# A change to a kernel

A Trainium2 kernel in raw Bass. Each change is traced through the code before it is run; then its result is given, and at the end why.

## The inputs

From the reference program:

~~~python
D_MODEL = 1024
BATCH = 1
SEQ = 1024
DEPTH = 1
N_MIXERS = 3
RMS_EPS = 1e-6
BLOCK = 128
NEG = -1e30
SWA_HEAD_DIM = 64
SWA_HEADS = D_MODEL // SWA_HEAD_DIM
SWA_KV_HEADS = SWA_HEADS // 8
SWA_GROUP = SWA_HEADS // SWA_KV_HEADS
WINDOW = 128
SB_HEAD_DIM = 64
SB_HEADS = D_MODEL // SB_HEAD_DIM
RET_QK_DIM = 256
RET_HEADS = D_MODEL // RET_QK_DIM
RET_V_DIM = 2 * RET_QK_DIM
D_FF = 4 * D_MODEL
N_A = len(range(0, DEPTH, N_MIXERS))
N_B = len(range(1, DEPTH, N_MIXERS))
N_C = len(range(2, DEPTH, N_MIXERS))
GRID_W = 64
CTX_LEN = 256
MLA_HEADS = 8
QK_NOPE = 64
QK_ROPE = 32
QK_DIM = QK_NOPE + QK_ROPE
V_DIM = 64
Q_LORA = 384
KV_LORA = 256
ROPE_THETA = 10000.0
Q_BLOCK = 128
F_GROUPS = 4
F_GROUP_DIM = 128
D_F = F_GROUPS * F_GROUP_DIM
OFF_Q = 0
OFF_KV = OFF_Q + Q_LORA
OFF_KPE = OFF_KV + KV_LORA
OFF_F = OFF_KPE + QK_ROPE
OFF_GA = OFF_F + D_F
OFF_GB = OFF_GA + D_MODEL
N_IN = OFF_GB + D_MODEL
N_EXPERTS = 16
D_EXPERT = 512
CAPACITY_FACTOR = 2
EPS = 1e-6
def setup_inputs(seed=0):
    out = dict(first_inputs(seed))
    for name, value in second_inputs(seed + 1).items():
        if name != "x":
            out[name + "_2"] = value
    return out
def setup_inputs(seed=0):
    import zlib
    import numpy as np
    out = dict(_drawn_inputs(seed))
    spreads = {}
    factors = {'attn_norm': 5.4,
     'mlp_norm': 3.021,
     'final_norm': 2.885,
     'swa_sinks': 2.858,
     'ctx_2': 8.0,
     'c_ctx_2': 8.0,
     'b_mod_2': 4.457,
     'norm1_g_2': 8.0,
     'q_a_norm_g_2': 8.0,
     'kv_a_norm_g_2': 8.0,
     'w_q_up_2': 4.603,
     'q_norm_g_2': 8.0,
     'k_norm_g_2': 8.0,
     'norm2_g_2': 8.0}
    for name, (base, spread) in spreads.items():
        noise = np.random.default_rng([zlib.crc32(name.encode()), seed]).standard_normal(out[name].shape)
        drawn = base * np.exp(spread * noise) if base else spread * noise
        out[name] = __import__('jax').numpy.asarray(drawn.astype(out[name].dtype))
    for name, factor in factors.items():
        out[name] = (out[name] * factor).astype(out[name].dtype)
    return out
~~~

## The kernel

This version passes the check below. Parts that the changes do not touch are left out, as marked.

~~~python
import itertools
from contextlib import ExitStack
import numpy as np
import concourse.bass as bass
from concourse import mybir
F32 = mybir.dt.float32
F32R = mybir.dt.float32r
U32 = mybir.dt.uint32
ALU = mybir.AluOpType
ACT = mybir.ActivationFunctionType
AX = mybir.AxisListType
P = 128
# ... lines 13 to 16 left out
KB = 1024
MLA_SCALE = 96.0 ** -0.5
O_CONST = 0
O_RING = 7 * KB
N_RAW, N_HL = 3, 4
O_HL = O_RING + N_RAW * 4 * KB
O_X = O_HL + N_HL * 8 * KB
O_U = O_X + 32 * KB
O_V = O_U + 64 * KB
# ... lines 26 to 29 left out
    def wait_ge(self, sem, value):
        if self.met.get(id(sem), 0) < value:
            self.met[id(sem)] = value
            self.e.wait_ge(sem, value)
class Steps:
    def __init__(self, sem):
        self.sem, self.value, self.taken = sem, {}, 0
    def plan(self, *steps):
        for s in steps:
            assert s not in self.value, s
            self.value[s] = len(self.value) + 1
# ... lines 41 to 44 left out
    def one(self, *step):
        self.taken += 1
        assert self.value[step] == self.taken, (step, self.value[step], self.taken)
        return self.sem, 1
class Loads:
    def __init__(self, sem):
        self.sem = sem
    def at(self, n):
        return self.sem, 16 * n
class Stage:
    def __init__(self, sem, name, pool=True):
        self.pe, self.act, self.dve = (Steps(sem(f"{name}_{e}")) for e in ("products", "act", "dve"))
        self.pool = Steps(sem(f"{name}_pool")) if pool else None
# ... lines 58 to 61 left out
def f(ap):
    return ap.bitcast(F32)
# ... lines 64 to 67 left out
def _program(nc, A, out, ctx):
    def sem(name):
        return ctx.enter_context(nc.semaphore(name))
    base = (nc.sbuf_base + 31) // 32 * 32
    ctx.enter_context(nc.sbuf_tensor("arena", [P, ARENA // 4], F32))
    psum = ctx.enter_context(nc.psum_tensor("psum", [P, 8, 512], F32))
    def at(name, shape, off, dt=F32):
        return nc.alloc_sbuf_tensor_at(name, [P] + list(shape), dt, offset=base + off)
    def pair(name, shape, off_hi, off_lo):
        return at(name + "_hi", shape, off_hi, F32R), at(name + "_lo", shape, off_lo, F32R)
    def bank(b, lo=0, hi=512):
        return psum[:, b, lo:hi]
    def two(b, c0=0, c1=1024):
        return psum[:, b:b + 2, :].rearrange("p b n -> p (b n)")[:, c0:c1]
    def half(i):
        return slice(512 * i, 512 * i + 512)
    ident = at("ident", [128], O_CONST)
    ones = at("ones", [128], O_CONST + 512)
    vec = at("vec", [128], O_CONST + 1024)
# ... lines 87 to 90 left out
    small = at("small", [128], O_CONST + 5120)
    st = at("st", [4, 16], O_CONST + 5632)
# ... lines 93 to 98 left out
    EPSV = vec[:, 112:113]
    INV1024, INV384, INV256 = vec[:, 113:114], vec[:, 114:115], vec[:, 115:116]
    INV_EPS, EPSEPS = vec[:, 117:119], vec[:, 119:120]
    GQD, GKD, GQK = vec[:, 124:125], vec[:, 125:126], vec[:, 126:127]
    consts, vec_in = Loads(sem("consts_in")), Loads(sem("vec_in"))
    def ident_rows(n):
        return ident[:, None, :].to_broadcast([P, n, P])
    def by_block(v, n):
        return v.unsqueeze(2).to_broadcast([P, n, P])
    turn = [0]
    def next_banks(n=1, but=()):
        b = turn[0]
        while b + n > 8 or set(but) & set(range(b, b + n)):
            b = (b + 1) % 8
        turn[0] = (b + n) % 8
        return b
    emptied = {}
    def claim(pe, b, n=1):
        for i in range(b, b + n):
            for mark in emptied.pop(i, ()):
                pe.wait_ge(*mark)
    def hand_over(b, n, *marks):
        for i in range(b, b + n):
            emptied[i] = marks
# ... lines 123 to 143 left out
    slot_freed, slot_loads, place_last = {}, {}, {}
# ... lines 145 to 180 left out
        src, (hi, lo) = x.src, w_hl[x.place]
# ... lines 182 to 185 left out
    def make_hi(act, upto):
        while made["hi"] <= min(upto, len(tiles) - 1):
            x = tiles[made["hi"]]
            for mark in x.ready:
                act.wait_ge(*mark)
            if x.place_before is not None:
                act.wait_ge(*tiles[x.place_before].done)
            for mark in resume_at.get(made["hi"], ()):
                act.wait_ge(*mark)
            src, hi, _ = parts_of(x)
            act.e.activation(hi, src, ACT.Copy).then_inc(w_hi, 1)
            made["hi"] += 1
    def make_lo(dve, upto):
        while made["lo"] <= min(upto, len(tiles) - 1):
            x = tiles[made["lo"]]
# ... lines 201 to 211 left out
    class Norm:
        def __init__(self, name, sg, n, sq, inv, width=T, slot=0, but=(), scale=None, col=0):
# ... lines 214 to 219 left out
        def plan_banks(self, but=()):
# ... lines 221 to 223 left out
        def square(self, act, k, x, *marks):
# ... lines 225 to 229 left out
            scale = 1.0 if self.scale is None else self.scale[:, k:k + 1]
# ... lines 231 to 246 left out
        def root(self, act, *marks):
            act.wait_ge(*self.s.pe(self.name, "sum"))
            for mark in marks:
                act.wait_ge(*mark)
            act.e.activation(st[:, self.slot, self.col], psum[:, self.b_sum, 0:self.nb], ACT.Sqrt,
                             bias=EPSV).then_inc(*self.s.act.one(self.name, "sd"))
# ... lines 253 to 279 left out
    class NormH(Norm):
        def __init__(self, name, sg, n, sq, inv, warm=None, **other):
# ... lines 282 to 293 left out
        def warm(self, act):
            act.e.activation(vec[:, self.warm_at:self.warm_at + 1], EPSV, ACT.Sqrt)
        def square_half(self, act, i, x, *marks):
# ... lines 297 to 301 left out
            scale = 1.0 if self.scale is None else self.scale[:, k:k + 1]
# ... lines 303 to 318 left out
        def root(self, act, i):
            act.wait_ge(*self.s.pe(self.name, "sum", i))
            act.e.activation(st[:, self.slot, 4 * i:4 * i + 4], psum[:, self.b_sums[i], 0:4], ACT.Sqrt,
                             bias=EPSV).then_inc(*self.s.act.one(self.name, "sd", i))
# ... lines 323 to 335 left out
    class NormRow(NormH):
# ... lines 337 to 350 left out
        def root(self, act, i):
            act.wait_ge(*self.s.pe(self.name, "sum", i))
            act.e.activation(self.row_of[:, half(i)], bank(self.b + i), ACT.Sqrt, bias=EPSV,
                             scale=1.0 / (128 * self.n)).then_inc(*self.s.act.one(self.name, "sd", i))
# ... lines 355 to 358 left out
    X = at("X", [8, 1024], O_X)
    x_in = [Loads(sem(f"x_in{i}")) for i in range(8)]
    sq = [at(f"sq{i}", [1024], O_V + (48 + 4 * i) * KB) for i in range(3)]
# ... lines 362 to 386 left out
        sp.e.dma_start(vec[:], A["vec"]).then_inc(vec_in.sem, 16)
# ... lines 388 to 393 left out
        for dst, src in ((ident, "ident"), (ones, "ones"), (gq, "gq"), (gk, "gk"), (rope, "rope")):
# ... lines 395 to 555 left out
    slot_freed[2] = [sw.dve("qr", 7, 1)]
# ... lines 557 to 780 left out
                    dve.e.tensor_tensor(sink_e, sink_e, ssum(j), ALU.add).then_inc(*sw.dve.one("sum", j))
# ... lines 782 to 913 left out
    turn[0] = 2
    nm2 = NormH("n2", so, 8, sq, INV1024, warm=121)
    nm2.b_sums = (0, 1)
# ... lines 917 to 991 left out
        slot_freed[raw_slot(o)] = [so.pe("n2", "sum", 1)]
# ... lines 993 to 1017 left out
        slot_freed[raw_slot(o)] = [ml.pe("u", N_G - 1, i)]
    slot_freed[2] = [lo_mark(T_UY[N_G - 1])]
# ... lines 1020 to 1294 left out
    def mod_step(dve, who, i, w, row, to):
        c = 48 * who + i // 2
        dst = (modb if i % 2 else mod)[:, c:c + 1]
# ... lines 1298 to 1569 left out
                e.tensor_tensor(buf(h, 0), buf(h, 0), buf(h, j), ALU.add).then_inc(*ml.dve.one(name, "add", h, j))
# ... lines 1571 to 1627 left out
    SH2, SC2, GT2 = mod[:, 24:32], mod[:, 32:40], mod[:, 40:48]
# ... lines 1629 to 1668 left out
    def project(pe, gs, i, after=None):
# ... lines 1670 to 1774 left out
    turn[0] = g_b[0]
# ... lines 1776 to 1817 left out
        def one(g):
            act.wait_ge(*fo.pe("e", g))
            act.e.activation(ex[:, 3 * g:3 * g + 3], psum[:, g_b[g] + 1, 0:3], ACT.Copy,
                             accum_out=y512[:, g:g + 1]).then_inc(*fo.act.one("e", g))
# ... lines 1822 to 2047 left out
    def gate_mods(dve, j):
        for i in range(4):
# ... lines 2050 to 2052 left out
            dst = (modb if n % 2 else mod)[:, n // 2:n // 2 + 1]
# ... lines 2054 to 2205 left out
    def latent_pe(pe):
# ... lines 2207 to 2241 left out
        for n in range(18):
            x, inv = (qs[0][:, n * P:n * P + P], INV384) if n < 8 else (ks[0][:, (n - 8) * P:(n - 7) * P], INV256)
# ... lines 2244 to 2439 left out
    def v_act(act, n):
# ... lines 2441 to 2443 left out
        act.e.activation(d, s, ACT.Copy, scale=rk[:, n:n + 1]).then_inc(*hd.act.one("v", n))
    def heads_dve(dve):
# ... lines 2446 to 2458 left out
        dve.e.tensor_reduce(kss, sP[:], AX.X, ALU.add).then_inc(*hd.dve.one("ssp"))
# ... lines 2460 to 2471 left out
        dve.e.tensor_tensor(by_n[:, 0:8], by_n[:, 0:8], qeps.unsqueeze(2).to_broadcast([P, 8, 8]), ALU.add).then_inc(
# ... lines 2473 to 2485 left out
        dve.e.tensor_tensor(by_n, by_n, rk2.unsqueeze(2).to_broadcast([P, 10, 8]), ALU.mult).then_inc(
            *hd.dve.one("mulk"))
        dve.wait_ge(*hd.dve("mulk"))
        dve.e.tensor_tensor(by_n, by_n, kss.unsqueeze(2).to_broadcast([P, 10, 8]), ALU.add).then_inc(
# ... lines 2490 to 2494 left out
        dve.e.tensor_tensor(rn8[:].rearrange("p (n h) -> p n h", h=8), rs8[:].rearrange("p (n h) -> p n h", h=8),
                            rk.unsqueeze(2).to_broadcast([P, 10, 8]), ALU.mult).then_inc(*hd.dve.one("rnk"))
        dve.wait_ge(*hd.dve("rnk"))
        dve.wait_ge(*hd.pool("sumk"))
        for n in range(10):
            dve.e.tensor_tensor(by_head(K_, n, 0, 64), by_head(K_, n, 0, 64), rn8[:, 8 * n:8 * n + 8].unsqueeze(2)
                                .to_broadcast([P, 8, 64]), ALU.mult).then_inc(*hd.dve.one("mulk", n))
            dve.e.tensor_tensor(by_head(K_, n, 64, 96), kpe[:, n, :].unsqueeze(1).to_broadcast([P, 8, 32]),
                                rs8[:, 8 * n:8 * n + 8].unsqueeze(2).to_broadcast([P, 8, 32]), ALU.mult).then_inc(
# ... lines 2504 to 2508 left out
        (d, s), hi = v_copy(n, 1), v_copy(n, 0)[0]
# ... lines 2510 to 2525 left out
    def heads_pool(pool):
        pool.wait_ge(*hd.act("sqp"))
        pool.e.tensor_tensor(kpe[:], kpe[:], gk[:].unsqueeze(1).to_broadcast([P, 10, 32]), ALU.mult).then_inc(
# ... lines 2529 to 2562 left out
    at_s = Stage(sem, "attn", pool=False)
# ... lines 2564 to 2672 left out
    def attn_pe(pe):
# ... lines 2674 to 2695 left out
        for n in STEPS:
# ... lines 2697 to 2703 left out
            if 0 <= n < 5 * N_U:
# ... lines 2705 to 2707 left out
                pe.wait_ge(*at_s.act("exp", 2 * u + 1))
# ... lines 2709 to 2725 left out
            for m_, c0, c1 in s_chunk(n):
                h, qb = divmod(m_, 8)
                if u > -2:
                    pe.wait_ge(*at_s.act("exp", 2 * u + 2 + t // 2 - t // 4))
# ... lines 2730 to 2734 left out
            if s_chunk(n) and t in (2, 4):
                m.then_inc(*at_s.pe.one("logits", 2 * u + 4 + t // 4))
# ... lines 2737 to 2739 left out
            if x and x[0] == "row":
# ... lines 2741 to 2744 left out
                else:
                    pe.wait_ge(*at_s.act("exp", 62 + i))
# ... lines 2747 to 2755 left out
    def attn_act(act):
        def turn_heads(who, h, i):
            D, nb, dst = heads_of(who)
            w = min(512, nb * P - 512 * i)
            act.wait_ge(*at_s.pe(who, h, i))
            if h > 1:
                act.wait_ge(*at_s.pe("logits", 8 * (h - 2) + 7))
            elif (who, h) == ("turn_k", 1):
                act.wait_ge(*hd.pe("v", 9))
            scale = 1.0
            if who == "turn_q":
                act.wait_ge(*hd.dve("gqk"))
                scale = GQK[0:96, :]
            act.e.activation(dst[h % 2][0][0:96, 512 * i:512 * i + w], psum[0:96, t_bank(who, h, i), 0:w],
                             ACT.Copy, scale=scale).then_inc(*at_s.act.one(who, h, i))
        def exponential(m):
# ... lines 2772 to 2775 left out
            act.e.activation(PB[m % 5][:], s_of(m), ACT.Exp, bias=nmx[:, m % 8:m % 8 + 1],
                             accum_out=msum(c)[:, z:z + 1]).then_inc(*at_s.act.one("exp", m))
        def split(c, i, *mark):
            sl = slice(4 * i, 4 * i + 4) if mark else slice(0, 8)
            act.wait_ge(*at_s.dve("row", c, i))
            act.wait_ge(*at_s.pe("turn_k", 7, 1))
            act.e.activation(o_of(c, 0)[:, sl, :], o_col(c)[:, sl, :], ACT.Copy).then_inc(
# ... lines 2783 to 2789 left out
        for n in STEPS:
# ... lines 2791 to 2811 left out
            if wide_at(n) is not None:
# ... lines 2813 to 2816 left out
                act.e.activation(wide[i][:].rearrange("p n (h d) -> p (n h) d", h=2),
                                 rinv[:, 8 * i:8 * i + 8].unsqueeze(2).to_broadcast([P, 8, 64]),
# ... lines 2819 to 2829 left out
    def attn_dve(dve):
        def turn_heads(who, h, i):
            D, nb, dst = heads_of(who)
            w = min(512, nb * P - 512 * i)
            hi, lo = (x[0:96, 512 * i:512 * i + w] for x in dst[h % 2])
            src = psum[0:96, t_bank(who, h, i), 0:w]
# ... lines 2836 to 2844 left out
        def largest(m):
            dve.wait_ge(*at_s.pe("logits", m))
            dve.e.tensor_reduce(nmx[:, m % 8:m % 8 + 1], s_of(m), AX.X, ALU.max, negate=True).then_inc(
                *at_s.dve.one("max", m))
        def part(m, i):
            dve.wait_ge(*at_s.pe("logits", m - 1 + i))
            dve.e.tensor_reduce(nmp[m // 2 % 2][:, i:i + 1], s_of(m, *((256, TA) if i else (0, 256))), AX.X, ALU.max,
# ... lines 2852 to 2864 left out
        def split(c, i, *mark):
            sl = slice(4 * i, 4 * i + 4) if mark else slice(0, 8)
            dve.wait_ge(*at_s.act("split", c, *mark))
            dve.e.tensor_tensor(o_of(c, 1)[:, sl, :], o_col(c)[:, sl, :], f(o_of(c, 0)[:, sl, :]),
# ... lines 2869 to 2875 left out
        for n in STEPS:
# ... lines 2877 to 2893 left out
                dve.e.tensor_tensor(lo[:], bank(t_bank("turn", n)), f(hi[:]), ALU.subtract).then_inc(
                    *at_s.dve.one("turn", n))
# ... lines 2896 to 2906 left out
            if is_invert(n):
                c = pair_of(n)
                dve.wait_ge(*at_s.act("exp", 16 * c + 15))
# ... lines 2910 to 2921 left out
    oT = pair("oT", [4, 1024], O_V + 28 * KB, O_V + 44 * KB)
    M = pair("M", [8, 1024], O_U, O_U + 32 * KB)
# ... lines 2924 to 2926 left out
    r1_in = Loads(sem("r1_in"))
    x1_in = [Loads(sem(f"x1_in{i}")) for i in range(4)]
    ga_in = [Loads(sem(f"ga_in{i}")) for i in range(3)]
    ts_in = [Loads(sem(f"ts_in{i}")) for i in range(3)]
    mg = Stage(sem, "merge", pool=False)
    ao_b, wo_b = {}, {}
    T_AO, T_OUT = [], []
    turn[0] = 2
    for j in range(8):
        for i in range(2):
            ao_b[j, i] = next_banks()
            mg.pe.plan(("ao", j, i))
            mg.dve.plan(("ga", j, i))
            if (j, i) == (7, 0):
                mg.dve.plan(("sum", 7, 0))
            if i == 0 and j:
                mg.dve.plan(("lo", j - 1))
# ... lines 2944 to 2971 stand in the diff
    resume_at[T_AO[3]] = [at_s.pe("times_v", 5 * N_U - 1)]
    def merge_pool(pool):
        def gates(j):
            if j > 2:
                pool.wait_ge(*mg.dve("sum", j - 3))
# ... lines 2977 to 2980 left out
        pool.e.dma_start(wr[:], A["w_r"]).then_inc(wr_in.sem, 16)
# ... lines 2982 to 2984 left out
        for j in range(2):
            pool.wait_ge(*at_s.pe("logits", 55 + 8 * j))
# ... lines 2987 to 2993 left out
        pool.e.dma_start(r1b[:], A["r1s"].to_broadcast([P, 1024])).then_inc(r1_in.sem, 16)
# ... lines 2995 to 2998 left out
    def merge_act(act):
        for j in range(8):
            make_hi(act, T_AO[min(j, 5)] + 4)
            if j < 7:
                act.wait_ge(*mg.dve("sum", j))
                act.e.activation(M[0][:, j, :], tsl[j % 3][:], ACT.Copy).then_inc(*mg.act.one("hi", j))
        for i in range(2):
            act.wait_ge(*mg.dve("sum", 7, i))
# ... lines 3007 to 3018 stand in the diff
            dve.wait_ge(*r1_in.at(1))
            dve.e.scalar_tensor_tensor(X[:, n, :], X[:, n, :], GF[:, n:n + 1], r1b[:], ALU.mult, ALU.mult).then_inc(
                *mg.dve.one("x1", n))
        def gate(j, i):
# ... lines 3023 to 3027 left out
        def add(j, sl, *mark):
            dve.wait_ge(*mg.dve("ga", j, mark[0] if mark else 1))
            dve.wait_ge(*ts_in[j % 3].at(j // 3 + 1))
            dve.e.tensor_tensor(tsl[j % 3][:, sl], gal[j % 3][:, sl], tsl[j % 3][:, sl], ALU.add).then_inc(
                *mg.dve.one("sum", j, *mark))
        def low(j, sl, *mark):
            dve.wait_ge(*mg.act("hi", j, *mark))
            dve.e.tensor_tensor(M[1][:, j, sl], tsl[j % 3][:, sl], f(M[0][:, j, sl]), ALU.subtract).then_inc(
                *mg.dve.one("lo", j, *mark))
        every = slice(0, 1024)
# ... lines 3038 to 3048 left out
        low(7, half(0), 0)
        add(7, half(1), 1)
        low(7, half(1), 1)
        for n in range(8):
# ... lines 3053 to 3073 stand in the diff
            w = use(pe, T_AO[j])
            if 0 in cs:
                claim(pe, b)
            for c in cs:
                pe.wait_ge(*o_split(c)[i])
# ... lines 3079 to 3089 left out
        for n in range(8):
            w = use(pe, T_OUT[n])
            for i in range(2):
                b = wo_b[n, i]
                claim(pe, b)
                for k in range(8):
                    pe.wait_ge(*(mg.dve("lo", k) if k < 7 else mg.dve("lo", 7, i)))
# ... lines 3097 to 3110 stand in the diff
    vrev = at("vrev", [128], O_U + 53 * KB + 512)
    idx = at("idx", [128], O_U + 54 * KB, U32)
    idxf = at("idxf", [128], O_U + 55 * KB)
    irev = at("irev", [128], O_U + 55 * KB + 512)
    tops = at("tops", [128], O_U + 58 * KB)
    va, ia, vb, ib = (tops[:, o:o + 16] for o in (0, 32, 80, 112))
    pick, step, icf = (at(x, [16], O_U + 58 * KB + 512 + 64 * i) for i, x in enumerate(("pick", "step", "icf")))
# ... lines 3118 to 3188 stand in the diff
                        psum[:, lt_b, 0:128].rearrange("p (a b e) -> p a b e", a=4, b=2),
                        r4.rearrange("p (b a) -> p a b", b=2).unsqueeze(3).to_broadcast([P, 4, 2, 16]),
# ... lines 3191 to 3202 stand in the diff
        e.reciprocal(su8, su8).then_inc(*rt.dve.one("inv"))
        dve.wait_ge(*rt.dve("inv"))
        e.tensor_tensor(aff[:], aff[:], by_expert(su8), ALU.mult).then_inc(*rt.dve.one("aff"))
        dve.wait_ge(*rt.pe("aff"))
        e.tensor_copy(cur[0][0:32, :], bank(af_b)[0:32, :]).then_inc(*rt.dve.one("cur"))
        dve.wait_ge(*rt.dve("cur"))
        for r in range(16):
            c0, c1 = cur[r % 2][0:32, :], cur[1 - r % 2][0:32, :]
            v8, i8 = vals[0:32, 8 * r:8 * r + 8], idx[0:32, 8 * r:8 * r + 8]
# ... lines 3212 to 3220 left out
        e.tensor_copy(vrev[0:32, :], vals[0:32, ::-1]).then_inc(*rt.dve.one("vrev"))
        e.tensor_copy(idxf[0:32, :], idx[0:32, :]).then_inc(*rt.dve.one("idxf"))
        e.tensor_copy(irev[0:32, :], idx[0:32, ::-1]).then_inc(*rt.dve.one("irev"))
        dve.wait_ge(*rt.pe("top"))
        e.tensor_copy(tops[:], psum[:, top_b, 0:128]).then_inc(*rt.dve.one("tops"))
        dve.wait_ge(*rt.dve("tops"))
        e.tensor_tensor(gcol[:], va, vb, ALU.max).then_inc(*rt.dve.one("gcol"))
        e.tensor_tensor(pick[:], va, vb, ALU.is_ge).then_inc(*rt.dve.one("pick"))
        e.scalar_tensor_tensor(step[:], ib, 512.0, ia, ALU.add, ALU.subtract).then_inc(*rt.dve.one("step"))
        dve.wait_ge(*rt.dve("step"))
        e.tensor_tensor(step[:], step[:], pick[:], ALU.mult).then_inc(*rt.dve.one("picked"))
        dve.wait_ge(*rt.dve("picked"))
        e.scalar_tensor_tensor(icf[:], ib, 512.0, step[:], ALU.add, ALU.subtract).then_inc(*rt.dve.one("icf"))
# ... lines 3234 to 3279 stand in the diff
            m = pe.e.transpose(bank(af_b)[0:32, n * P:n * P + P], aff[:, 2 * n:2 * n + 2, :].rearrange("p a b -> p (a b)"),
# ... lines 3281 to 3309 stand in the diff
            m = pe.e.matmul(bank(g2_b + i), ones[:], dg2[:, 4 * i:4 * i + 4, :].rearrange("p a b -> p (a b)"),
# ... lines 3311 to 3316 stand in the diff
    hv = at("hv", [512], O_U + 26 * KB)
    hT = pair("hT", [4, P], O_U + 28 * KB, O_U + 30 * KB)
    ye = [at(f"ye{i}", [1024], O_U + (32 + 4 * i) * KB) for i in range(2)]
    xg_in = [Loads(sem(f"xg_in{i}")) for i in range(2)]
    ye_out = [Loads(sem(f"ye_out{i}")) for i in range(2)]
    moe = Stage(sem, "moe", pool=False)
    xe_b, gu_b, ht_b, ye_b = next_banks(2), [next_banks() for _ in range(2)], next_banks(), next_banks(2)
    T_G, T_D = {}, {}
    T_E0 = len(tiles)
# ... lines 3326 to 3335 left out
            steps(("turn" if steps == moe.pe.plan else "xe", 0, h))
# ... lines 3337 to 3342 left out
    for e_ in range(16):
# ... lines 3344 to 3355 left out
            moe.act.plan(("silu", e_ + 1))
            moe.dve.plan(("hv", e_ + 1))
        for c in range(4):
            moe.pe.plan(("down", e_, c))
# ... lines 3360 to 3371 stand in the diff
        for t in range(2, T_SO[7] + 1):
            load_tile(sp, t)
        up_sp(sp)
        down_sp(sp)
        for t in range(T_F[0], len(tiles)):
            load_tile(sp, t)
    def gather(pool, e_):
        i = e_ % 2
        if e_ > 1:
            pool.wait_ge(*moe.pe("turn", *((0, 1) if e_ == 2 else (e_ - 2,))))
# ... lines 3382 to 3388 stand in the diff
            in_offset=bass.IndirectOffsetOnAxis(ap=icol[:, e_:e_ + 1], axis=0)).then_inc(xg_in[i].sem, 16)
    def moe_pool(pool):
        for e_ in range(3):
            gather(pool, e_)
        for e_ in range(16):
# ... lines 3394 to 3399 left out
            else:
                for k in range(5):
                    pool.wait_ge(*row_out[k].at(4 if k == 0 else 3))
            pool.e.indirect_dma_start(
                out=out, out_offset=bass.IndirectOffsetOnAxis(ap=icol[:, e_:e_ + 1], axis=0), in_=ye[i][:],
# ... lines 3405 to 3407 left out
    def moe_act(act):
        def turn_in(e_):
# ... lines 3410 to 3412 left out
            act.e.activation(flat(xe[e_ % 2][0]), two(xe_b), ACT.Copy).then_inc(*moe.act.one("xe", e_))
        def silu(e_):
# ... lines 3415 to 3417 left out
            act.e.activation(hs[:], bank(gu_b[0]), ACT.Silu).then_inc(*moe.act.one("silu", e_))
# ... lines 3419 to 3443 left out
    def moe_dve(dve):
        def turn_in(e_):
            hi, lo = xe[e_ % 2]
            dve.wait_ge(*moe.act("xe", e_))
            dve.e.tensor_tensor(flat(lo), two(xe_b), f(flat(hi)), ALU.subtract).then_inc(*moe.dve.one("xe", e_))
# ... lines 3449 to 3454 left out
        def scale(e_):
            dve.wait_ge(*moe.pe("down", e_, 3))
            dve.wait_ge(*rt.act("g2"))
# ... lines 3458 to 3460 left out
            dve.e.scalar_tensor_tensor(ye[e_ % 2][:], two(ye_b), gcol[:, e_:e_ + 1], g2b[:], ALU.mult,
# ... lines 3462 to 3471 left out
        for e_ in range(16):
            for c in range(4):
# ... lines 3474 to 3479 left out
                if c == 1 and e_:
                    scale(e_ - 1)
# ... lines 3482 to 3488 left out
        scale(15)
    def moe_pe(pe):
        def turn_in(e_):
# ... lines 3492 to 3494 left out
            for k in range(8):
                m = pe.e.transpose(two(xe_b)[:, k * P:k * P + P], xg[e_ % 2][:, k * P:k * P + P], ident[:])
# ... lines 3497 to 3544 left out
    with nc.Block() as block:
        @block.sync
        def _(e):
# ... lines 3548 to 3552 left out
            for k in range(5):
                sp.wait_ge(*row_out[k].at(4 if k == 0 else 3))
# ... lines 3555 to 3580 left out
def constants():
# ... lines 3582 to 3585 left out
    sl = slopes()
    b = np.stack([np.where(ok, -sl[h] * dist, np.float32(-1e30)) for h in range(16)]).astype(np.float32)
    c["bias"] = np.ascontiguousarray(np.stack([b[:8], b[8:]], 1).transpose(0, 2, 1, 3))
    inv = (1.0 / (np.float32(10000.0) ** (np.arange(8, dtype=np.float32) / np.float32(8)))).astype(np.float32)
# ... lines 3590 to 3609 left out
def lay_out(x, attn_norm, mlp_norm, final_norm, swa_w_qkv, swa_sinks, swa_w_o, mlp_w_up, mlp_w_down,
# ... lines 3611 to 3618 left out
    def vec(v):
# ... lines 3620 to 3680 left out
~~~

## The check

Each version is built for the chip and then run in the instruction-level simulator with its race detector on. The run must end, and the outputs must be finite and agree with the reference within bounds. A version can fail by a data race, a semaphore race, a deadlock, NaN or inf, wrong values, a read of memory that it has not written, or a refusal by the build. The simulator fills memory that was never written with NaN and refuses most reads of bytes that still belong to an earlier tile. The race detector takes semaphore waits and drains, with what follows from them, as order. Queue order serves between TensorE's matmuls and transposes, except in the row-tile case below; on another engine it does not order a compute instruction's write after an earlier compute instruction's read, whatever the distance. It also counts as data races, when nothing orders them, two engines on one PSUM bank and 32-partition quadrant, reads included; two matmuls from different row tiles of one tiling mode into one bank and quadrant; and two Pool instructions in which different Q7 cores both read or both write the same 16 partitions, the cores being counted from each operand's start partition. A wait on an engine's compute instruction covers its earlier compute instructions. Most reads of SBUF or PSUM bytes last written under another tensor's name are refused, padding included.

## Change 1, to the kernel above

~~~diff
--- before.py
+++ after.py
@@ -2944,28 +2944,57 @@
         mg.dve.plan(*([("sum", j)] if j < 7 else [("lo", 7, 0), ("sum", 7, 1), ("lo", 7, 1)]))
         mg.act.plan(*([("hi", j)] if j < 7 else [("hi", 7, i) for i in range(2)]))
         T_AO.append(tile("w_ao", j, mg.pe("ao", j, 1), 512))
+    rt = Stage(sem, "router", pool=False)
+    lg_b = next_banks(2)
+    LG = (lg_b, lg_b + 1)
+    bB_b, bw_b = next_banks(2, LG), next_banks(1, LG)
     for n in range(8):
         if n == 0:
             mg.dve.plan(("x1", 0))
-        if n == 2:
-            mg.dve.plan(("wrs",))
         for i in range(2):
-            wo_b[n, i] = next_banks()
+            wo_b[n, i] = next_banks(1, LG)
             mg.pe.plan(("wo", n, i))
             mg.dve.plan(("x", n, i))
+            if i == 0 and n:
+                mg.dve.plan(("xlo", n - 1))
             if (n, i) == (7, 0):
-                mg.dve.plan(("n4", "add", 7, 0))
+                mg.dve.plan(("xlo", 7, 0), ("n4", "add", 7, 0))
         if n < 7:
             mg.dve.plan(("x1", n + 1))
-        if n < 7:
-            mg.act.plan(("n4", "sq", n))
+            mg.act.plan(("n4", "sq", n), ("xhi", n))
             if n:
                 mg.dve.plan(("n4", "add", n))
+            rt.pe.plan(("lg", n))
+        if n == 1:
+            rt.pe.plan(("bw",))
+        if n == 2:
+            rt.pe.plan(("bB",))
         T_OUT.append(tile("w_out", n, mg.pe("wo", n, 1)))
-    nm4 = NormH("n4", mg, 8, sq, INV1024, warm=123)
-    mg.act.plan(("n4", "sq", 7, 0), ("n4", "sd", 0), ("n4", "sq", 7, 1), ("n4", "sd", 1))
-    mg.dve.plan(("n4", "add", 7, 1))
+    nm4 = NormH("n4", mg, 8, sq, INV1024, warm=123, but=LG)
+    for i in range(2):
+        mg.act.plan(("xhi", 7, i), ("n4", "sq", 7, i))
+    mg.act.plan(("n4", "sd", 0), ("n4", "sd", 1))
+    mg.dve.plan(("xlo", 7, 1), ("n4", "add", 7, 1))
     mg.pe.plan(("n4", "sum", 0), ("n4", "sum", 1))
+    rt.dve.plan(*[(x,) for x in ("wrs", "wl", "e2", "two", "mask", "zero", "bw", "dgB", "dgA", "dg2", "cb", "bl", "lgT",
+                                 "r", "byr", "plus", "max", "sub", "sdl", "sum", "inv", "aff", "cur")])
+    rt.act.plan(("wh",), ("bh",), ("lgT",), ("sdh",))
+    XS = [pair(f"xs{i}", [1024], O_V + 8 * i * KB, O_V + (8 * i + 4) * KB) for i in range(2)]
+    dgB, dgA = at("dgB", [8, P], O_V + 16 * KB), at("dgA", [8, P], O_V + 32 * KB)
+    WH = at("WH", [8, 32], O_V + 20 * KB, F32R)
+    bw = at("bw", [8, 16], O_V + 21 * KB)
+    dg2 = at("dg2", [8, P], O_V + 28 * KB)
+    BHL = at("BHL", [1024], O_V + 36 * KB, F32R)
+    LM = at("LM", [8, P], O_U + 12 * KB, F32R)
+    lgT = at("lgT", [1024], O_U + 40 * KB)
+    wr = at("wr", [8, 16], O_CONST + 6144)
+    wrs = at("wrs", [8, 16], O_CONST + 6656)
+    SDC = at("SDC", [72], O_CONST + 6656, F32R)
+    cb, E2, mask = small[:, 64:80], small[0:32, 80:96], small[:, 96:104]
+    sd4, r4 = st[:, 0, 0:8], st[:, 1, 0:8]
+    wr_in = Loads(sem("wr_in"))
+    def by_expert(v):
+        return v.unsqueeze(2).to_broadcast([P, 8, 16])
     for i in range(2):
         resume_at[T_AO[i]] = [at_s.pe("logits", 55)]
     resume_at[T_AO[2]] = [at_s.pe("logits", 63)]
@@ -3007,12 +3036,27 @@
             act.e.activation(M[0][:, 7, half(i)], tsl[1][:, half(i)], ACT.Copy).then_inc(*mg.act.one("hi", 7, i))
         for n in range(8):
             make_hi(act, T_OUT[n] + 3)
+            if n == 0:
+                act.wait_ge(*rt.dve("wrs"))
+                act.e.activation(WH[:, :, 0:16], wrs[:], ACT.Copy).then_inc(*rt.act.one("wh"))
+            if n == 4:
+                act.wait_ge(*rt.pe("bB"))
+                act.e.activation(BHL[0:96, :], two(bB_b)[0:96, :], ACT.Copy).then_inc(*rt.act.one("bh"))
             if n < 7:
                 nm4.square(act, n, X[:, n, :], mg.dve("x", n, 1))
+                if n > 1:
+                    act.wait_ge(*rt.pe("lg", n - 2))
+                act.e.activation(XS[n % 2][0][:], X[:, n, :], ACT.Copy).then_inc(*mg.act.one("xhi", n))
         nm4.warm(act)
+        act.wait_ge(*rt.pe("lg", 5))
         for i in range(2):
+            act.wait_ge(*mg.dve("x", 7, i))
+            act.e.activation(XS[1][0][:, half(i)], X[:, 7, half(i)], ACT.Copy).then_inc(*mg.act.one("xhi", 7, i))
             nm4.square_half(act, i, X[:, 7, :], mg.dve("x", 7, i))
-            nm4.root(act, i)
+        nm4.root(act, 0)
+        act.wait_ge(*rt.pe("logits", 0))
+        act.e.activation(lgT[0:32, half(0)], bank(lg_b)[0:32, :], ACT.Copy).then_inc(*rt.act.one("lgT"))
+        nm4.root(act, 1)
     def merge_dve(dve):
         def x1(n):
             dve.wait_ge(*x1_in[n // 2].at(1))
@@ -3053,21 +3097,67 @@
             make_lo(dve, T_OUT[n] + 3)
             if n == 0:
                 x1(0)
-            if n == 2:
-                dve.wait_ge(*wr_in.at(1))
-                dve.e.tensor_tensor(wrs[:], wr[:], by_expert(SC2), ALU.mult).then_inc(*mg.dve.one("wrs"))
             for i in range(2):
                 dve.wait_ge(*mg.pe("wo", n, i))
                 dve.wait_ge(*mg.dve("x1", n))
                 dve.e.scalar_tensor_tensor(X[:, n, half(i)], bank(wo_b[n, i]), GT1[:, n:n + 1], X[:, n, half(i)],
                                            ALU.mult, ALU.add).then_inc(*mg.dve.one("x", n, i))
+                if i == 0:
+                    if n:
+                        dve.wait_ge(*mg.act("xhi", n - 1))
+                        x_low(dve, n - 1, slice(0, 1024)).then_inc(*mg.dve.one("xlo", n - 1))
+                    for_router(dve, n)
                 if (n, i) == (7, 0):
+                    dve.wait_ge(*mg.act("xhi", 7, 0))
+                    x_low(dve, 7, half(0)).then_inc(*mg.dve.one("xlo", 7, 0))
                     nm4.add_half(dve, 0)
             if n < 7:
                 x1(n + 1)
             if 0 < n < 7:
                 nm4.add(dve, n)
+        dve.wait_ge(*mg.act("xhi", 7, 1))
+        x_low(dve, 7, half(1)).then_inc(*mg.dve.one("xlo", 7, 1))
         nm4.add_half(dve, 1)
+    def x_low(dve, n, sl):
+        hi, lo = XS[n % 2]
+        return dve.e.tensor_tensor(lo[:, sl], X[:, n, sl], f(hi[:, sl]), ALU.subtract)
+    def for_router(dve, n):
+        e = dve.e
+        if n == 0:
+            dve.wait_ge(*wr_in.at(1))
+            e.tensor_tensor(wrs[:], wr[:], by_expert(SC2), ALU.mult).then_inc(*rt.dve.one("wrs"))
+        if n == 1:
+            dve.wait_ge(*rt.act("wh"))
+            e.tensor_tensor(WH[:, :, 16:32], wrs[:], f(WH[:, :, 0:16]), ALU.subtract).then_inc(*rt.dve.one("wl"))
+            e.tensor_tensor(E2, ident[0:32, 0:16], ident[0:32, 16:32], ALU.add).then_inc(*rt.dve.one("e2"))
+            e.tensor_tensor(mask, ident[:, 0:8], ident[:, 32:40], ALU.add).then_inc(*rt.dve.one("two"))
+            dve.wait_ge(*rt.dve("two"))
+            e.tensor_tensor(mask, mask, ident[:, 64:72], ALU.add).then_inc(*rt.dve.one("mask"))
+            dve.wait_ge(*rt.dve("wl"))
+            e.tensor_tensor(SDC[:], ident[:, 0:72], ident[:, 0:72], ALU.subtract).then_inc(*rt.dve.one("zero"))
+            e.tensor_tensor(bw[:], wr[:], by_expert(SH2), ALU.mult).then_inc(*rt.dve.one("bw"))
+        if n == 2:
+            e.tensor_tensor(dgB[:], ident_rows(8), by_block(SH2, 8), ALU.mult).then_inc(*rt.dve.one("dgB"))
+        if n == 3:
+            e.tensor_tensor(dgA[:], ident_rows(8), by_block(SC2, 8), ALU.mult).then_inc(*rt.dve.one("dgA"))
+        if n == 4:
+            e.tensor_tensor(dg2[:], ident_rows(8), by_block(GT2, 8), ALU.mult).then_inc(*rt.dve.one("dg2"))
+            dve.wait_ge(*rt.pe("bw"))
+            e.tensor_reduce(cb, psum[:, bw_b, 0:128].rearrange("p (k e) -> p e k", k=8), AX.X, ALU.add).then_inc(
+                *rt.dve.one("cb"))
+        if n == 5:
+            dve.wait_ge(*rt.act("bh"))
+            e.tensor_tensor(BHL[64:96, :], two(bB_b)[64:96, :], f(BHL[64:96, :]), ALU.subtract).then_inc(
+                *rt.dve.one("bl"))
+    def logits(pe, k, *halves):
+        for i in range(2):
+            if halves and i not in halves:
+                continue
+            pe.wait_ge(*(mg.dve("xlo", k, i) if k == 7 else mg.dve("xlo", k)))
+            for x in range(2):
+                m = pe.e.matmul(psum[0:32, lg_b + i, :], WH[:, k, :], XS[k % 2][x][:, half(i)], start=(k, x) == (0, 0),
+                                stop=(k, x) == (7, 1))
+        return m
     def merge_pe(pe):
         def ao(j, i, cs):
             b = ao_b[j, i]
@@ -3097,14 +3187,26 @@
                     m = mm3(pe.e, bank(b), cols(w, k, 128), ch(M, k, 512 * i, 512 * i + 512), k == 0, k == 7)
                 m.then_inc(*mg.pe.one("wo", n, i))
                 hand_over(b, 1, mg.dve("x", n, i))
-    wr = at("wr", [8, 16], O_CONST + 6144)
-    wrs = at("wrs", [8, 16], O_CONST + 6656)
-    dgA, dgS, dgB = (at(x, [8, P], O_U + 4 * i * KB) for i, x in enumerate(("dgA", "dgS", "dgB")))
-    bB = at("bB", [1024], O_U + 12 * KB)
-    bw = at("bw", [8, 16], O_U + 16 * KB)
-    cb = at("cb", [16], O_U + 17 * KB)
-    sd4, r4 = st[:, 0, 0:8], st[:, 1, 0:8]
-    lgT = at("lgT", [1024], O_U + 40 * KB)
+            if n == 1:
+                claim(pe, lg_b, 2)
+                pe.wait_ge(*rt.act("wh"))
+                pe.wait_ge(*rt.dve("wl"))
+            if n:
+                logits(pe, n - 1).then_inc(*rt.pe.one("lg", n - 1))
+            if n == 2:
+                claim(pe, bw_b)
+                pe.wait_ge(*rt.dve("bw"))
+                pe.e.matmul(psum[:, bw_b, 0:128], ones[:], bw[:].rearrange("p k e -> p (k e)"), start=True,
+                            stop=True).then_inc(*rt.pe.one("bw"))
+                hand_over(bw_b, 1, rt.dve("cb"))
+            if n == 3:
+                claim(pe, bB_b, 2)
+                pe.wait_ge(*rt.dve("dgB"))
+                for i in range(2):
+                    m = pe.e.matmul(bank(bB_b + i), ones[:], dgB[:, 4 * i:4 * i + 4, :].rearrange("p a b -> p (a b)"),
+                                    start=True, stop=True)
+                m.then_inc(*rt.pe.one("bB"))
+                hand_over(bB_b, 2, rt.dve("bl"))
     aff = at("aff", [8, 16], O_U + 44 * KB)
     cur = [at(f"cur{i}", [512], O_U + (45 + 2 * i) * KB) for i in range(2)]
     vals = at("vals", [128], O_U + 53 * KB)
@@ -3118,71 +3220,68 @@
     gcol = at("gcol", [16], O_U + 56 * KB)
     icol = at("icol", [16], O_U + 57 * KB, U32)
     row = [at(f"row{i}", [1024], O_V + (40 + 4 * i) * KB) for i in range(5)]
-    dg2 = at("dg2", [8, P], O_U + 60 * KB)
     g2b = at("g2b", [1024], O_U + 40 * KB)
-    wr_in = Loads(sem("wr_in"))
     row_out = [Loads(sem(f"row_out{i}")) for i in range(5)]
-    rt = Stage(sem, "router", pool=False)
-    lg_b, bw_b = next_banks(2, nm4.b_sums), next_banks(1, nm4.b_sums)
-    lt_b, bB_b, af_b = next_banks(), next_banks(2), next_banks()
-    rt.pe.plan(("bw",), ("logits", 0), ("logits", 1), ("turn",), ("bB",), ("aff",))
-    rt.dve.plan(*[(x,) for x in ("bw", "dgB", "dgA", "r", "dgS", "cb", "lgT", "byr", "plus", "max", "sub", "sum", "inv",
-                                 "aff", "cur")])
-    rt.act.plan(("lgT",), ("exp",), ("bB",))
-    row_b = []
-    for r in range(16):
-        row_b.append(next_banks(2))
+    ROWS = [*range(8, 16), *range(8)]
+    row_b = {8: next_banks(2, LG)}
+    lt_b = next_banks(1, LG)
+    for r in (9, 10):
+        row_b[r] = next_banks(2)
+    af_b, sd_b, g2_b = next_banks(), next_banks(), next_banks(2)
+    rt.pe.plan(("logits", 0), ("row", 8), ("logits", 1), ("turn",), ("row", 9), ("row", 10), ("aff",), ("sdT",), ("g2",))
+    rt.act.plan(("row", 8), ("exp",), ("row", 9), ("row", 10), ("lm",), ("g2",))
+    for r in ROWS[3:]:
+        row_b[r] = next_banks(2)
         rt.pe.plan(("row", r))
         rt.act.plan(("row", r))
     for r in range(16):
         rt.dve.plan(("max8", r), ("idx8", r))
         if r < 15:
             rt.dve.plan(("out8", r))
-    top_b, g2_b = next_banks(), next_banks(2)
-    rt.pe.plan(("top",), ("g2",))
+    top_b = next_banks()
+    rt.pe.plan(("top",))
     rt.dve.plan(("vrev",), ("idxf",), ("irev",), ("tops",), ("gcol",), ("pick",), ("step",), ("picked",), ("icf",),
-                ("icol",), ("dg2",))
-    rt.act.plan(("g2",))
+                ("icol",))
     sm8, su8 = small[:, 0:8], small[:, 8:16]
-    def by_expert(v):
-        return v.unsqueeze(2).to_broadcast([P, 8, 16])
     def router_pool(pool):
-        for r in range(16):
+        for i, r in enumerate(ROWS):
             pool.wait_ge(*rt.act("row", r))
             dst = A["h2s"] if r < 8 else out
             n = r % 8
-            pool.e.dma_start(dst[n * P:n * P + P, :], row[r % 5][:]).then_inc(row_out[r % 5].sem, 16)
+            pool.e.dma_start(dst[n * P:n * P + P, :], row[i % 5][:]).then_inc(row_out[i % 5].sem, 16)
+    def row_act(act, i):
+        r = ROWS[i]
+        act.wait_ge(*rt.pe("row", r))
+        if i > 4:
+            act.wait_ge(*row_out[i % 5].at(i // 5))
+        scale = r4[:, r:r + 1] if r < 8 else 1.0
+        act.e.activation(row[i % 5][:], two(row_b[r]), ACT.Copy, scale=scale).then_inc(*rt.act.one("row", r))
     def router_act(act):
-        act.wait_ge(*rt.pe("logits", 0))
-        act.e.activation(lgT[0:16, half(0)], bank(lg_b)[0:16, :], ACT.Copy).then_inc(*rt.act.one("lgT"))
+        act.wait_ge(*mg.act("n4", "sd", 1))
+        act.wait_ge(*rt.dve("zero"))
+        act.e.activation(SDC[:, 0:8], sd4, ACT.Copy)
+        act.e.activation(SDC[:, 64:72], sd4, ACT.Copy).then_inc(*rt.act.one("sdh"))
+        row_act(act, 0)
         act.wait_ge(*rt.dve("sub"))
         act.e.activation(aff[:], aff[:], ACT.Exp).then_inc(*rt.act.one("exp"))
-        act.wait_ge(*rt.pe("bB"))
-        act.e.activation(bB[:], two(bB_b), ACT.Copy).then_inc(*rt.act.one("bB"))
-        act.e.activation(vec[:, 127:128], EPSV, ACT.Silu)
-        for r in range(16):
-            act.wait_ge(*rt.pe("row", r))
-            if r > 4:
-                act.wait_ge(*row_out[r % 5].at(r // 5))
-            scale = r4[:, r:r + 1] if r < 8 else 1.0
-            act.e.activation(row[r % 5][:], two(row_b[r]), ACT.Copy, scale=scale).then_inc(*rt.act.one("row", r))
-        make_hi(act, T_E0 + 3)
+        row_act(act, 1)
+        row_act(act, 2)
+        act.wait_ge(*rt.pe("sdT"))
+        for n in range(8):
+            m = act.e.activation(LM[0:72, n, :], psum[0:72, sd_b, 0:P], ACT.Copy, scale=mask[0:72, n:n + 1])
+        m.then_inc(*rt.act.one("lm"))
         act.wait_ge(*rt.pe("g2"))
         act.e.activation(g2b[:], two(g2_b), ACT.Copy).then_inc(*rt.act.one("g2"))
+        act.e.activation(vec[:, 127:128], EPSV, ACT.Silu)
+        for i in range(3, 16):
+            row_act(act, i)
+        make_hi(act, T_E0 + 3)
     def router_dve(dve):
         e = dve.e
-        dve.wait_ge(*mg.pe("wo", 7, 1))
-        e.tensor_tensor(bw[:], wr[:], by_expert(SH2), ALU.mult).then_inc(*rt.dve.one("bw"))
-        for name, d, v in (("dgB", dgB, SH2), ("dgA", dgA, SC2)):
-            e.tensor_tensor(d[:], ident_rows(8), by_block(v, 8), ALU.mult).then_inc(*rt.dve.one(name))
+        dve.wait_ge(*rt.pe("logits", 1))
+        e.tensor_copy(lgT[0:32, half(1)], bank(lg_b + 1)[0:32, :]).then_inc(*rt.dve.one("lgT"))
         dve.wait_ge(*mg.act("n4", "sd", 1))
         e.reciprocal(r4, sd4).then_inc(*rt.dve.one("r"))
-        e.tensor_tensor(dgS[:], ident_rows(8), by_block(sd4, 8), ALU.mult).then_inc(*rt.dve.one("dgS"))
-        dve.wait_ge(*rt.pe("bw"))
-        e.tensor_reduce(cb[:], psum[:, bw_b, 0:128].rearrange("p (k e) -> p e k", k=8), AX.X, ALU.add).then_inc(
-            *rt.dve.one("cb"))
-        dve.wait_ge(*rt.pe("logits", 1))
-        e.tensor_copy(lgT[0:16, half(1)], bank(lg_b + 1)[0:16, :]).then_inc(*rt.dve.one("lgT"))
         dve.wait_ge(*rt.pe("turn"))
         dve.wait_ge(*rt.dve("r"))
         e.tensor_tensor(aff[:].rearrange("p (a b) e -> p a b e", b=2),
@@ -3191,12 +3290,14 @@
                         ALU.mult).then_inc(*rt.dve.one("byr"))
         dve.wait_ge(*rt.dve("byr"))
         dve.wait_ge(*rt.dve("cb"))
-        e.tensor_tensor(aff[:], aff[:], cb[:].unsqueeze(1).to_broadcast([P, 8, 16]), ALU.add).then_inc(
+        e.tensor_tensor(aff[:], aff[:], cb.unsqueeze(1).to_broadcast([P, 8, 16]), ALU.add).then_inc(
             *rt.dve.one("plus"))
         dve.wait_ge(*rt.dve("plus"))
         e.tensor_reduce(sm8, aff[:], AX.X, ALU.max).then_inc(*rt.dve.one("max"))
         dve.wait_ge(*rt.dve("max"))
         e.tensor_tensor(aff[:], aff[:], by_expert(sm8), ALU.subtract).then_inc(*rt.dve.one("sub"))
+        dve.wait_ge(*rt.act("sdh"))
+        e.tensor_tensor(SDC[:, 32:40], sd4, f(SDC[:, 0:8]), ALU.subtract).then_inc(*rt.dve.one("sdl"))
         dve.wait_ge(*rt.act("exp"))
         e.tensor_reduce(su8, aff[:], AX.X, ALU.add).then_inc(*rt.dve.one("sum"))
         dve.wait_ge(*rt.dve("sum"))
@@ -3234,46 +3335,44 @@
         dve.wait_ge(*rt.dve("icf"))
         e.tensor_copy(icol[:], icf[:]).then_inc(*rt.dve.one("icol"))
         make_lo(dve, T_E0 + 3)
-        e.tensor_tensor(dg2[:], ident_rows(8), by_block(GT2, 8), ALU.mult).then_inc(*rt.dve.one("dg2"))
+    def row_pe(pe, r):
+        n = r % 8
+        claim(pe, row_b[r], 2)
+        if r == 0:
+            pe.wait_ge(*rt.act("lm"))
+            pe.wait_ge(*rt.dve("bl"))
+            pe.wait_ge(*rt.dve("dgA"))
+        for k in range(8):
+            o, x = two(row_b[r])[:, k * P:k * P + P], X[:, k, n * P:n * P + P]
+            if r < 8:
+                if k % 4 == 0:
+                    pe.e.matmul(bank(row_b[r] + k // 4), LM[0:72, n, :], BHL[0:72, half(k // 4)], start=True, stop=False,
+                                skip_group_check=True)
+                m = pe.e.matmul(o, x, dgA[:, k, :], start=False, stop=k % 4 == 3, skip_group_check=True)
+            else:
+                m = pe.e.transpose(o, x, ident[:])
+        m.then_inc(*rt.pe.one("row", r))
+        hand_over(row_b[r], 2, rt.act("row", r))
     def router_pe(pe):
-        def logits(k):
-            for i in range(2):
-                pe.wait_ge(*mg.dve("x", k, i))
-                m = pe.e.matmul(psum[0:16, lg_b + i, :], wrs[:, k, :], X[:, k, half(i)], start=k == 0, stop=k == 7)
-                if k == 7:
-                    m.then_inc(*rt.pe.one("logits", i))
         nm4.sums(pe, 0)
-        claim(pe, lg_b, 2)
-        pe.wait_ge(*mg.dve("wrs"))
-        for k in range(2):
-            logits(k)
+        logits(pe, 7, 0).then_inc(*rt.pe.one("logits", 0))
+        hand_over(lg_b, 1, rt.act("lgT"))
+        row_pe(pe, 8)
+        logits(pe, 7, 1).then_inc(*rt.pe.one("logits", 1))
+        hand_over(lg_b + 1, 1, rt.dve("lgT"))
         nm4.sums(pe, 1)
-        for k in range(2, 5):
-            logits(k)
-        claim(pe, bw_b)
-        pe.wait_ge(*rt.dve("bw"))
-        pe.e.matmul(psum[:, bw_b, 0:128], ones[:], bw[:].rearrange("p k e -> p (k e)"), start=True, stop=True).then_inc(
-            *rt.pe.one("bw"))
-        hand_over(bw_b, 1, rt.dve("cb"))
-        for k in range(5, 8):
-            logits(k)
-        hand_over(lg_b, 1, rt.act("lgT"))
-        hand_over(lg_b + 1, 1, rt.dve("lgT"))
         claim(pe, lt_b)
         pe.wait_ge(*rt.act("lgT"))
         pe.wait_ge(*rt.dve("lgT"))
+        pe.wait_ge(*rt.dve("e2"))
         for n in range(8):
             o = 32 * (n % 4) + 16 * (n // 4)
-            m = pe.e.transpose(psum[:, lt_b, o:o + 16], lgT[0:16, n * P:n * P + P], ident[0:16, 0:16])
+            m = pe.e.matmul(psum[:, lt_b, o:o + 16], lgT[0:32, n * P:n * P + P], E2, start=n == 0, stop=n == 7,
+                            skip_group_check=True)
         m.then_inc(*rt.pe.one("turn"))
         hand_over(lt_b, 1, rt.dve("byr"))
-        claim(pe, bB_b, 2)
-        pe.wait_ge(*rt.dve("dgB"))
-        for i in range(2):
-            m = pe.e.matmul(bank(bB_b + i), ones[:], dgB[:, 4 * i:4 * i + 4, :].rearrange("p a b -> p (a b)"),
-                            start=True, stop=True)
-        m.then_inc(*rt.pe.one("bB"))
-        hand_over(bB_b, 2, rt.act("bB"))
+        row_pe(pe, 9)
+        row_pe(pe, 10)
         claim(pe, af_b)
         pe.wait_ge(*rt.dve("aff"))
         for n in range(4):
@@ -3281,29 +3380,10 @@
                                ident[:])
         m.then_inc(*rt.pe.one("aff"))
         hand_over(af_b, 1, rt.dve("cur"))
-        for r in range(16):
-            n = r % 8
-            claim(pe, row_b[r], 2)
-            if r == 0:
-                pe.wait_ge(*rt.dve("dgS"))
-                pe.wait_ge(*rt.act("bB"))
-            for k in range(8):
-                o, x = two(row_b[r])[:, k * P:k * P + P], X[:, k, n * P:n * P + P]
-                if r < 8:
-                    if k % 4 == 0:
-                        pe.e.matmul(bank(row_b[r] + k // 4), dgS[:, n, :], bB[:, half(k // 4)], start=True, stop=False,
-                                    skip_group_check=True)
-                    m = pe.e.matmul(o, x, dgA[:, k, :], start=False, stop=k % 4 == 3, skip_group_check=True)
-                else:
-                    m = pe.e.transpose(o, x, ident[:])
-            m.then_inc(*rt.pe.one("row", r))
-            hand_over(row_b[r], 2, rt.act("row", r))
-        claim(pe, top_b)
-        pe.wait_ge(*rt.dve("irev"))
-        for i, x in enumerate((vals, idxf, vrev, irev)):
-            m = pe.e.transpose(psum[:, top_b, 32 * i:32 * i + 32], x[0:32, :], ident[0:32, 0:32])
-        m.then_inc(*rt.pe.one("top"))
-        hand_over(top_b, 1, rt.dve("tops"))
+        claim(pe, sd_b)
+        pe.wait_ge(*rt.dve("sdl"))
+        pe.e.transpose(psum[0:72, sd_b, 0:P], f(SDC[:]), ident[:]).then_inc(*rt.pe.one("sdT"))
+        hand_over(sd_b, 1, rt.act("lm"))
         claim(pe, g2_b, 2)
         pe.wait_ge(*rt.dve("dg2"))
         for i in range(2):
@@ -3311,6 +3391,14 @@
                             start=True, stop=True)
         m.then_inc(*rt.pe.one("g2"))
         hand_over(g2_b, 2, rt.act("g2"))
+        for r in ROWS[3:]:
+            row_pe(pe, r)
+        claim(pe, top_b)
+        pe.wait_ge(*rt.dve("irev"))
+        for i, x in enumerate((vals, idxf, vrev, irev)):
+            m = pe.e.transpose(psum[:, top_b, 32 * i:32 * i + 32], x[0:32, :], ident[0:32, 0:32])
+        m.then_inc(*rt.pe.one("top"))
+        hand_over(top_b, 1, rt.dve("tops"))
     xg = [at(f"xg{i}", [1024], O_U + 4 * i * KB) for i in range(2)]
     xe = [pair(f"xe{i}", [8, P], O_U + (8 + 8 * i) * KB, O_U + (12 + 8 * i) * KB) for i in range(2)]
     hs = at("hs", [512], O_U + 24 * KB)
@@ -3360,12 +3448,16 @@
             T_D[e_, c] = tile("w_e", 12 * e_ + 8 + c, moe.pe("down", e_, c))
     moe.dve.plan(("ye", 15))
     for i in range(15):
-        free = [mg.pe("n4", "sum", 1), mg.dve("lo", 7, 1)]
+        free = [rt.pe("logits", 1), mg.pe("n4", "sum", 1), mg.dve("lo", 7, 1)]
+        if i == 7:
+            free.append(rt.pe("g2"))
+        if i in (8, 9):
+            free.append(rt.pe("row", 7))
         if i >= 10:
             free += [row_out[k].at(4 if k == 0 else 3) for k in range(5)]
         slot_freed[N_RAW + i] = slot_freed.get(N_RAW + i, []) + free
     for i in range(8):
-        slot_freed[N_RAW + 15 + i] = [rt.pe("row", 15)]
+        slot_freed[N_RAW + 15 + i] = [rt.pe("row", 7)]
     place_tiles(T_F[0], T_E0, [(T_F[0] + k) % N_RAW for k in range(N_RAW)])
     place_tiles(T_E0, len(tiles), [(T_E0 + k) % N_RAW for k in range(N_RAW)] + list(range(N_RAW, N_RAW + 23)))
     def weights_sp(sp):
@@ -3382,7 +3474,7 @@
         else:
             pool.wait_ge(*rt.pe("row", 7))
             for k in range(5):
-                pool.wait_ge(*row_out[k].at(2 if k < 3 else 1))
+                pool.wait_ge(*row_out[k].at(4 if k == 0 else 3))
         pool.wait_ge(*rt.dve("icol"))
         pool.e.indirect_dma_start(
             out=xg[i][:], out_offset=None, in_=A["h2s"],
~~~

### Trace

1. The hunks, in order.
- Planning: `rt` is created earlier. `lg_b`, `bB_b` and `bw_b` are drawn before the `wo_b` banks, which now avoid `LG`. New plans `xhi`, `xlo`, `lg`, `bw`, `bB`. New buffers XS, dgB, dgA, WH, bw, dg2, BHL in O_V, LM in O_U, and SDC on the bytes of wrs.
- merge_act: WH, BHL, the hi halves of XS, and lgT.
- merge_dve: `x_low`, `for_router`, and a helper `logits` for PE.
- merge_pe: logits one block late, bw after n=2, bB after n=3.
- Router buffers, banks, plans, and the row order `ROWS`.
- router_act, router_dve, router_pe: split logits, sdT, lm, g2 moved forward.
- slot_freed marks, and the gather's row_out counts.

2. Step order against `one()`'s assertion. rt.pe is planned lg0, lg1, bw, lg2, bB, lg3..lg6. merge_pe runs lg0 at n=1, lg1 then bw at n=2, lg2 then bB at n=3, and lg6 at n=7. They agree. The router part (logits 0, row 8, logits 1, turn, rows 9 and 10, aff, sdT, g2, rows, top) also agrees.

3. rt.dve: wrs=1, wl=2, e2=3, two=4, mask=5, zero=6, bw=7, dgB=8, dgA=9, dg2=10, cb=11, bl=12, lgT=13. `for_router` emits 1 at n=0, 2 to 7 at n=1, 8 at n=2, 9 at n=3, 10 and 11 at n=4, 12 at n=5. rt.act runs wh, bh, lgT, sdh, row 8, exp, rows 9 and 10, lm, g2, as planned. For mg.dve at n=7: x(7,0), xlo 6, xlo(7,0), add(7,0), x(7,1), xlo(7,1), add(7,1), equal to the plan. No assertion is met.

4. Banks by hand. `turn[0] = 2` before the ao loop. Sixteen single draws run 2..7,0,1 twice and leave turn at 2. `lg_b = next_banks(2)` gives 2 and 3, turn 4. `next_banks(2, LG)` gives bB_b = 4, that is banks 4 and 5, turn 6. `next_banks(1, LG)` gives bw_b = 6, turn 7. The wo draws skip 2 and 3:
n0: 7,0; n1: 1,4; n2: 5,6; n3: 7,0; n4: 1,4; n5: 5,6; n6: 7,0; n7: 1,4.

5. Does the bw bank return in time? After n=2, PE claims bank 6, waiting on the mark x(2,1), and hands it over with `rt.dve("cb")`. Its next user is wo(5,1). DVE emits cb in `for_router(dve, 4)`, after x(4,0), which needs only wo(4,0). PE reaches wo(5,1) later than that, and cb's own input bw was issued at n=2. This pair has no cycle.

6. Does the bB pair return in time? After n=3, PE runs `claim(pe, bB_b, 2)`, with old marks x(1,1) for bank 4 and x(2,0) for bank 5, both long reachable. It waits for dgB=8, emitted at n=2. The two matmuls then run, followed by `hand_over(bB_b, 2, rt.dve("bl"))`. From there `emptied[4]` and `emptied[5]` hold rt.dve at 12.
At n=4, i=0 uses bank 1, with its mark x(1,0). At i=1, `b = wo_b[n, i]` is 4 and `claim(pe, b)` pops the mark, so PE waits for rt.dve >= 12. The highest value PE waited for on that semaphore before is 8 (dgB), so the `met` shortcut does not drop the wait.

7. Who raises rt.dve to 12? Only this, in `for_router` under `if n == 5`: `e.tensor_tensor(BHL[64:96, :], two(bB_b)[64:96, :], ...)` with `rt.dve.one("bl")`. merge_dve calls `for_router(dve, n)` inside `if i == 0`, after `dve.wait_ge(*mg.pe("wo", n, i))`. For n=5 that is wo(5,0). Before it, DVE must also pass n=4, i=1, whose wait is `mg.pe("wo", 4, 1)`.
So DVE stands at wo(4,1) with rt.dve at 11. PE stands in the claim before the matmuls of wo(4,1), which need rt.dve at 12. Neither can move.

8. Could another path open the cycle? ACT at n=4 waits for `rt.pe("bB")`, which PE has issued, and writes `bh`. That does not raise rt.dve. Every rt.dve increment is issued on the DVE stream in the asserted order, so 12 cannot appear earlier. The Trainium skill says VectorE's queue is strict FIFO, and that PE's window moves only LDWEIGHTS forward, with matmuls in program order. The semaphore wait stands in PE's own stream before those matmuls. Bank 4 for wo(4,1) follows from printed draws alone, because the lines from `turn[0] = 2` to the wo draws are all shown.

9. The remaining new data, briefly. WH has columns 0:16 hi and 16:32 lo, XS hi and lo both pass through it, and E2 adds rows p and p+16, so the logits are complete. The lt_b group starts once and writes disjoint columns, which the cleared written-bits permit. LM rows n, 32+n, 64+n hold sd hi, lo, hi against BHL hi, hi, lo, which is the intended product. BHL is written on partitions 0:96 and read on 0:72.

10. SDC over wrs: `zero` comes after DVE's waits on wh and wl, the last readers of wrs. All 72 columns are written under SDC's name before the transpose. XS reuse waits for lg n-2, and for xhi 7 for lg 5. row_out ends at 4 for slot 0 and 3 for the others, as the gather expects. LM shares bytes with xe[0] lo, but that write follows PE's turn, which comes after row 7. The old contents of O_V+0..28 KB, where r1b may lie, stand in left-out lines and stay open.

11. Weighing. Steps 6 and 7 give a certain cycle on every schedule: PE at wo(4,1) waits for `bl`, and DVE emits `bl` only after wo(5,0). The open question on r1b is only possible, and no build rule is seen broken. The forecast is a hang midway through the w_out products, at n=4, i=1.

Verdict before the run: it deadlocks (chance of passing: 3 in 100).

### Result

The version deadlocked.

~~~text
DeadlockException: Deadlock detected!
simulate(): machine quiescent with 44 timeline(s) still parked — deadlock:
  core 0 I-1252: parked on SemWait { wait: SyncWait { sync_type: semaphore, id: 226, ant_name: Some("router_products"), wait_mode: sem_ge_imm, wait_value: Some(12), wait_reg: None }, receive_overhead_ns: 0 }
  core 0 I-20063: parked on SemWait { wait: SyncWait { sync_type: semaphore, id: 228, ant_name: Some("router_dve"), wait_mode: sem_ge_imm, wait_value: Some(12), wait_reg: None }, receive_overhead_ns: 29 }
~~~

## Trying a fix

Steps 6 and 7 found it: `router_dve` 12 is `bl`, awaited by PE's claim of bank 4 for wo(4,1), but issued after wo(5,0). `router_products` 12 is logits 1, likely a load queued behind. `bl` must precede wo(4,1); moving it into block 4 keeps every bank and plan.

~~~diff
--- before.py
+++ after.py
@@ -3146,5 +3146,4 @@
             e.tensor_reduce(cb, psum[:, bw_b, 0:128].rearrange("p (k e) -> p e k", k=8), AX.X, ALU.add).then_inc(
                 *rt.dve.one("cb"))
-        if n == 5:
             dve.wait_ge(*rt.act("bh"))
             e.tensor_tensor(BHL[64:96, :], two(bB_b)[64:96, :], f(BHL[64:96, :]), ALU.subtract).then_inc(
~~~

`bl` now follows `cb` after x(4,0), so its number stays 12. Its input `bh` needs only bB, issued before wo(4,0), and ACT work through `xhi` 3, for which DVE already waits; ACT's `make_hi` before `bh` needs no product of block 4. PE then gets banks 4 and 5. Bank 6 returns with `cb`. The remaining risk is a fault the hang hid: O_V bytes such as r1b's, or left-out marks. Chance of passing: 84 in 100.

The patched version passed the check.

The pass confirms that raising `bl` in block 4 cures the cycle; it was not run on a chip. The patch gives up some slack: DVE now waits for `bh` before x(4,1), and wo(4,1) still waits for `bl`. That `make_hi` needs no product of block 4 rested partly on left-out lines. Untried: bB after block 5, with `bl` before wo(7,1).

## Why change 1 failed

The code decides it: a bank's claim waits for its hand-over mark, so that mark may not depend on the product behind the claim. Before the change bB ran in `router_pe`, after all w_out products, in banks drawn after theirs. The waits are in the program, and the Trainium skill's page "Debugging Trainium Hangs" names unsatisfiable semaphore waits as a cause, so a chip would hang too (not run).

The trace in hindsight. The trace's forecast was right. Steps 4, 6 and 7 hold and decided it.

Step 10 left the old contents under the new O_V buffers open because those lines are left out. The failing run does not settle this. The patched version passed with the same buffers, which answers it for the check only.

To carry over. When a change draws long-held PSUM banks from a rotating allocator ahead of a loop that draws from the same rotation, list the banks per trip. For each reuse, check that the hand-over mark is raised before the other engine needs the product that waits on it.
